# A change to a kernel

A Trainium2 kernel in raw Bass. Each change is traced through the code before it is run; then its result is given, and at the end why.

## The inputs

From the reference program:

~~~python
D_MODEL = 2048
BATCH = 1
SEQ = 256
DEPTH = 1
DEC_BATCH = 8
DEC_SEQ = 4
PAST_LEN = 1024
PAGE_SIZE = 128
MIX_WIDTH = D_MODEL
A_WIDTH = MIX_WIDTH // 2
A_GROUPS = 8
A_CH = A_WIDTH // A_GROUPS
A_CHUNK = 128
B_WIDTH = MIX_WIDTH - A_WIDTH
B_HEADS = 8
B_HEAD_DIM = B_WIDTH // B_HEADS
B_KV_HEADS = 2
B_GQA = B_HEADS // B_KV_HEADS
IDX_HEADS = 16
IDX_DIM = 64
TOPK_MAX = 256
Q_BLOCK = 128
REL_BUCKETS = 32
REL_MAX_DIST = 128
MEM_LEN = 256
MEM_HEADS = 4
MEM_HEAD_DIM = 128
MEM_WIDTH = MEM_HEADS * MEM_HEAD_DIM
N_GROUPS = 4
EXPERTS_PER_GROUP = 4
N_EXPERTS = N_GROUPS * EXPERTS_PER_GROUP
TOP_K_IN_GROUP = 2
EXPERT_FF = 512
EPS = 1e-6
IN_SIZES = (A_WIDTH, A_WIDTH, B_HEADS * B_HEAD_DIM, B_KV_HEADS * B_HEAD_DIM, B_KV_HEADS * B_HEAD_DIM, IDX_HEADS * IDX_DIM, IDX_DIM, IDX_HEADS)
IN_COLS = 2 * A_WIDTH + B_HEADS * B_HEAD_DIM + 2 * B_KV_HEADS * B_HEAD_DIM + IDX_HEADS * IDX_DIM + IDX_DIM + IDX_HEADS
kernel_name = 'hymba_gmlp_dsa_hmoe_decode_step'
~~~

The reference program's inputs, by name, type and shape:

~~~text
x_prompt: float32 [1, 256, 2048]
x_sample: float32 [8, 4, 2048]
cache_k: float32 [1, 80, 128, 2, 128]
cache_v: float32 [1, 80, 128, 2, 128]
cache_idx_k: float32 [1, 80, 128, 64]
cache_mem_k: float32 [1, 8, 256, 4, 128]
cache_mem_v: float32 [1, 8, 256, 4, 128]
page_table: int32 [8, 8]
mem_prompt: float32 [1, 256, 2048]
norm_mix: float32 [1, 2048]
w_in: float32 [1, 2048, 4688]
a_vnorm: float32 [1, 8, 128]
a_ws: float32 [1, 8, 128, 128]
a_b: float32 [1, 8, 128]
b_qnorm: float32 [1, 128]
b_knorm: float32 [1, 128]
rel_bias: float32 [32, 8]
w_out: float32 [1, 2048, 2048]
norm_mem: float32 [1, 2048]
mem_wq: float32 [1, 2048, 512]
mem_wk: float32 [1, 2048, 512]
mem_wv: float32 [1, 2048, 512]
mem_qnorm: float32 [1, 128]
mem_knorm: float32 [1, 128]
mem_wo: float32 [1, 512, 2048]
norm_ffn: float32 [1, 2048]
w_group: float32 [1, 2048, 4]
b_group: float32 [1, 4]
w_router: float32 [1, 2048, 16]
b_router: float32 [1, 16]
w_gate: float32 [1, 16, 2048, 512]
w_up: float32 [1, 16, 2048, 512]
w_down: float32 [1, 16, 512, 2048]
~~~

## The kernel

This version passes the check below. Parts that the changes do not touch are left out, as marked.

~~~python
import numpy as np
import concourse.bass as bass
from concourse import mybir
from contextlib import ExitStack
F32 = mybir.dt.float32
I32 = mybir.dt.int32
U32 = mybir.dt.uint32
ALU = mybir.AluOpType
ACT = mybir.ActivationFunctionType
AX = mybir.AxisListType
D = 2048
T = 256
NB, NS = 8, 4
R = NB * NS
NT = T + R
KT = D // 128
# ... lines 17 to 23 left out
CAP = 64
# ... lines 25 to 33 left out
NBLK = NBK + NOVF
# ... lines 35 to 38 left out
ROWS = (128, 128, R)
# ... lines 40 to 55 left out
def shape_constants():
    c = np.zeros((128, NCONST + NT), np.float32)
    def put(name, a):
        at, w = CONST_COLS[name]
        c[:a.shape[0], at:at + w] = a
# ... lines 61 to 94 left out
def decode_step(nc, consts, buckets, x_prompt, x_sample, cache_k, cache_v, cache_idx_k, cache_mem_k,
# ... lines 96 to 100 left out
    with ctx:
# ... lines 102 to 109 left out
        MSLOT = 4096
        ring = sb("ring", 6 * MSLOT)
        def slot(i):
            return ring[:, (i % NSLOT) * SLOT:(i % NSLOT + 1) * SLOT].rearrange("p (k n) -> p k n", k=4)
        cursor = [NSLOT * SLOT]
        def early(w):
            at = cursor[0]
            cursor[0] += w
            assert cursor[0] <= 6 * MSLOT
            return ring[:, at:at + w]
# ... lines 120 to 134 left out
        X = sb("X", 6144)
        hx = X[:, :].rearrange("p (t d) -> p t d", t=3)
# ... lines 137 to 140 left out
        NC = sb("NC", 2 * KT * NT)
        nT_ = NC[:, 0:KT * NT]
# ... lines 143 to 145 left out
        C_ = NC[:, KT * NT:2 * KT * NT]
        mixT = C_[:, :].rearrange("p (k t) -> p k t", k=KT)
        memT = C_[:, 0:4096].rearrange("p (k t) -> p k t", k=KT)
        XNN = sb("XNN", 4400 + 2048)
        XN = XNN[:, 0:4400]
# ... lines 151 to 153 left out
        hT2 = XNN[:, 0:KT * NT].rearrange("p (k t) -> p k t", k=KT)
        nT2 = mixT
        sq_sum, sq_tmp = XNN[:, 4608:4608 + NT], XNN[:, 4896:4896 + NT]
# ... lines 157 to 159 left out
        NAT = XNN[:, 4400:6448]
# ... lines 161 to 165 left out
        nine = sb("nine", MSLOT)
# ... lines 167 to 183 left out
        def cc(name, rows=128):
            at, w = CONST_COLS[name]
            return cst[0:rows, at:at + w]
        ident = cc("ident")
        PS = ctx.enter_context(nc.psum_tensor("PS", [128, 8, 512], F32))
        toep = dram("toep", [8, 128, 385])
        nsc = dram("nsc", [NT, D])
        xts = dram("xts", [128, KT * NT])
        sems = {}
        def S(name):
            if name not in sems:
                sems[name] = ctx.enter_context(nc.semaphore(name))
            return sems[name]
# ... lines 197 to 204 left out
        ITEM_OF = {(k, c): n for n, (k, c, _) in enumerate(ITEMS)}
        NITEM = len(ITEMS)
        N_OUT, N_MQ = ITEM_OF["out", 0], ITEM_OF["mq", 0]
# ... lines 208 to 290 left out
        PSF = PS[:, :, :].rearrange("p b n -> p (b n)")
        mvv = mv[:, :].rearrange("p (t c) -> p t c", t=2)
        mkTv = mkT[:, :].rearrange("p (h k) -> p h k", h=4)
        mqTv = mqT.rearrange("p (h t) -> p h t", h=4)
        SQv = SQ[:, :].rearrange("p (u k) -> p u k", u=4)
        UB = XN[:, 0:1024].rearrange("p (u k) -> p u k", u=4)
        PTU = XN[:, 3584:4096].rearrange("p (u c k) -> p u c k", u=2, c=2)
        PTU_m = X[:, 5632:6144].rearrange("p (u c k) -> p u c k", u=2, c=2)
        def mem_raw(b):
            return stageM[:, 1024 * b:1024 * b + 1024] if b < 4 else ring[:, 5 * MSLOT + 1024 * (b - 4):5 * MSLOT + 1024 * (b - 3)]
        def mem_keys(b):
            x = XN[:, 1024 * b:1024 * b + 1024] if b < 4 else C_[:, 1024 * (b - 4):1024 * (b - 3)] if b < 6 else \
                XNN[:, 5424:6448] if b == 6 else X[:, 4608:5632]
            return x.rearrange("p (h k) -> p h k", h=4)
        def mem_values(b):
            return mem_raw(b).rearrange("p (r c) -> p r c", r=2)
        PBm = XN[:, 0:256]
        PTm = XN[:, 256:512].rearrange("p (r k) -> p r k", r=2)
        m_rows = XN[:, 1024:2048]
# ... lines 310 to 318 stand in the diff
        NL = len(LOTS)
        def lot_of(wv, e, part):
            return wv[e, :, part * MSLOT:(part + 1) * MSLOT] if wv is down_v else wv[e, :, part, :]
        xg = nT_[:, 0:D].rearrange("p (b d) -> p b d", b=2)
        XT = C_[:, 1536:2560].rearrange("p (i h r) -> p i h r", i=8, h=2)
        XT2 = mkT[:, 0:1024].rearrange("p (i h r) -> p i h r", i=8, h=2)
        gain_x = gcol[:, 48:64].rearrange("p (h i) -> p i h", h=2).unsqueeze(3).broadcast_to([128, 8, 2, CAP])
        sg, hid = C_[:, 2560:3072], C_[:, 3072:3584]
        hT = C_[:, 3584:3840].rearrange("p (f r) -> p f r", f=4)
        hTs = C_[:, 4416:4416 + 4 * STRIP].rearrange("p (f r) -> p f r", f=4)
        sg_star, hid_star = SQ[:, 0:256], SQ[:, 256:512]
        ysb = XN[:, 0:2048].rearrange("p (b x) -> p b x", b=2)
        tabS = sb("tabS", NBLK, U32)
        tabF = small[:, 256:256 + 3 * NBLK]
        rnk, s32, l32, later = (small[:, 352 + 16 * i:368 + 16 * i] for i in range(4))
        strips = small[:, 416:424].rearrange("p (s b) -> p s b", s=2)
# ... lines 335 to 350 left out
        def rows_of(b):
            return XT2 if b == BSTAR + 1 else XT
# ... lines 353 to 358 left out
        hot0, rank0, passed0 = natS[:, 64:256].rearrange("p (t r) -> p t r", t=3), natS[:, 24:27], natS[:, 28:31]
# ... lines 360 to 364 left out
        NLOT = NEXP * NL
        HELD = [(NLOT - 2 + i) % NRING for i in range(2)]
        SPARE = [i for i in range(NRING) if i not in HELD][:NL]
        FREED = NLOT + NRING - 2
# ... lines 369 to 410 left out
        def _(sp):
            for t in range(2):
                sp.dma_start(hx[:, t, :], x_prompt[0, t * 128:(t + 1) * 128, :]).then_inc(S(f"x_in{t}"), 16)
            sp.dma_start(hx[0:R, 2, :], x_sample.rearrange("b s d -> (b s) d")).then_inc(S("x_in2"), 16)
            n = 0
            for kind, c, wv in ITEMS + [("wo", c, wo_v[:, :, c * 512:(c + 1) * 512]) for c in range(4)]:
                if (kind, c) == ("out", 2):
                    rw = routeW.rearrange("p (k n) -> p k n", k=KT)
                    sp.wait_ge(S("routew_zero"), 1)
                    for cols, w in ((rw[:, :, 0:4], w_group), (rw[:, :, 4:20], w_router)):
                        sp.dma_start(cols, w[0].rearrange("(k p) n -> p k n", p=128)).then_inc(S("routew_in"), 16)
                    for cols, b in ((routeB[:, 0:4], b_group), (routeB[:, 4:20], b_router)):
                        sp.dma_start(cols, bass.AP(b.tensor, 0, [[0, 128], [1, b.shape[1]]])).then_inc(S("routew_in"), 16)
                if n == 0:
                    sp.dma_start(W80, wv).then_inc(S("w80_in"), 16)
                    n = 4
                    continue
                for q in range(4 if kind != "wo" else 1):
                    if n >= 2 * NSLOT:
                        sp.wait_ge(S("ring_free"), n - NSLOT + 1)
                    sp.dma_start(slot(n)[:, :, 0:wv.shape[2]], wv[:, 4 * q:4 * q + 4, :])\
                        .then_inc(S(f"ring_in{n % NSLOT}"), 16)
                    n += 1
                    if n == 9:
                        sp.wait_ge(S("x_laid_v"), 4)
                        sp.wait_ge(S("x_laid_a"), 8)
                        sp.dma_start(xts, C_).then_inc(S("xT_saved"), 16)
                        for t in range(2):
                            sp.dma_start(memX[:, t, :], mem_prompt[0, t * 128:(t + 1) * 128, :]).then_inc(S(f"mem_in{t}"), 16)
            sp.wait_ge(S("stored_in6"), 16 * 5)
            for e in range(NEXP):
                expert = e
                if e == NFIXED:
                    sp.wait_ge(S("hot_ready"), 3)
                if e >= NFIXED:
# ... lines 446 to 451 stand in the diff
                    sp.dma_start(ring_at[lot % NRING], lot_of(wv, expert, part)).then_inc(S(f"moe_in{lot % NRING}"), 16)
            sp.wait_ge(S("route_ready"), 1)
            nov = sp.value_load(ids_nov, min_val=0, max_val=NOVF)
            sp.wait_ge(S("moe_free"), FREED)
            with sp.Fori(0, NOVF) as b:
                with sp.If(b < nov):
                    e = sp.value_load(ids[0:1, bass.ds(b + 91, 1)], min_val=0, max_val=NEXP - 1)
                    for i, (wv, part) in enumerate(LOTS):
                        sp.wait_ge(S("moe_free"), b * NL + (FREED - NL + i + 1))
                        sp.dma_start(ring_at[SPARE[i]], lot_of(wv, e, part)).then_inc(S(f"moe_in{SPARE[i]}"), 16)
            for n, (t, x) in enumerate(LAST):
                sp.wait_ge(S("y_ready"), n + 1)
                y, row = (y_prompt, t * 128) if t < 2 else (y_sample, 0)
                sp.dma_start(bass.AP(y.tensor, row * D + 512 * x, [[D, ROWS[t]], [1024, 2], [1, 512]]),
                             hx[0:ROWS[t], t, :].rearrange("p (h x c) -> p h x c", h=2, x=2)[:, :, x, :])\
                    .then_inc(S("y_stored"), 16)
            sp.wait_ge(S("y_stored"), 16 * len(LAST))
        @block.gpsimd
        def _(pool):
# ... lines 471 to 482 left out
            for j in range(13):
                if j == 3:
                    pool.wait_ge(S("ring_free"), 4 * N_OUT)
# ... lines 486 to 489 left out
                elif j < 12:
# ... lines 491 to 512 left out
            for t in range(3):
                pool.wait_ge(S("row_out"), 4 * t + 4)
                pool.dma_start(nsc[t * 128:t * 128 + ROWS[t], :], hx[0:ROWS[t], t, :]).then_inc(S("n_out"), 16)
# ... lines 516 to 518 left out
            def block_rows(b, buf, done):
                nc.gpsimd.indirect_dma_start(xg[:, buf, :], None, nsc.rearrange("t (h d) -> (t h) d", h=2),
                                             bass.IndirectOffsetOnAxis(ap=tabS[:, b:b + 1], axis=0),
                                             bounds_check=2 * NT - 1, oob_is_err=False).then_inc(S(done), 16)
            for b in range(1, NBK):
                if b >= 2:
                    pool.wait_ge(S("xt_ready"), b - 1)
                block_rows(b, b % 2, f"xg_in{b % 2}")
            pool.wait_ge(S("route_ready"), 1)
            nov = pool.value_load(ids_nov, min_val=0, max_val=NOVF)
            for b in range(NOVF):
                with pool.If(nov > b):
                    pool.wait_ge(S("xt_ready"), NBK + b)
                    block_rows(NBK + b, 1, "ov_x")
        @block.tensor
        def _(pe):
# ... lines 535 to 538 left out
            def first_rows():
                for t in range(3):
                    pe.wait_ge(S(f"x_in{t}"), 16)
                    for q in range(4):
# ... lines 543 to 547 left out
                        for i in range(4):
                            k = 4 * q + i
                            last = tr(PS[:, g % 8, 128 * i:128 * i + ROWS[t]], hx[0:ROWS[t], t, 128 * k:128 * k + 128],
                                      ident[0:ROWS[t], 0:ROWS[t]])
# ... lines 552 to 557 left out
            def row_scales():
                pe.wait_ge(S("rs_diag"), 2)
                for t in range(3):
                    last = mm(PS[:, 6, t * 128:t * 128 + ROWS[t]], ones_row[0:ROWS[t], :],
                              rs_diag[0:ROWS[t], t * 128:t * 128 + ROWS[t]], start=True, stop=True)
# ... lines 563 to 568 left out
            def products(n):
# ... lines 570 to 576 left out
                for q in range(4):
# ... lines 578 to 580 left out
                    for k in range(4):
                        kt = 4 * q + k
                        if n == 0:
# ... lines 584 to 587 left out
                            continue
# ... lines 589 to 600 left out
                    last.then_inc(S("ring_free"), 1)
# ... lines 602 to 606 left out
            def fold(n):
# ... lines 608 to 610 left out
                if n == 0:
                    for t in range(3):
                        last = tr(bank[0:ROWS[t], width * t:width * t + width], spart[0:width, t * 128:t * 128 + ROWS[t]],
# ... lines 614 to 723 left out
            def first_keys(b):
                pe.wait_ge(S("acc_out"), N_OUT - 1)
                for c in range(2):
                    for half in range(2):
# ... lines 728 to 730 left out
                        elif g >= 2:
# ... lines 732 to 763 left out
            def memory_rows():
                for t in range(2):
                    pe.wait_ge(S(f"mem_in{t}"), 16)
                    for q in range(4):
                        bank = group()
                        for i in range(4):
                            last = tr(bank[:, 128 * i:128 * i + 128], memX[:, t, 4 * q + i:D:KT], ident)
# ... lines 771 to 875 left out
            pe.nop().then_inc(S("moe_free"), 2)
            def turned(n, q, j, lhs, src, width=4):
# ... lines 878 to 886 left out
            for c in range(4):
                for q in range(4):
                    next_slot()
                    for j in range(4):
                        if c and q == 0:
                            pe.wait_ge(S("h_add"), 4 * (c - 1) + j + 1)
                        last = turned(N_OUT + c, q, j, None, mixT)
                        if q == 3 and j < 3:
                            last.then_inc(S("h_sum"), 1)
                    last.then_inc(S("ring_free"), 1)
# ... lines 897 to 915 left out
            for q in range(4):
                next_slot()
                pe.wait_ge(S("h_laid"), 4 * q + 4)
                for h in range(4):
                    last = turned(N_MQ, q, h, None, nT)
                    if q == 3 and h < 3:
                        last.then_inc(S("q_turned"), 1)
                    if q < 3 and h == 3:
                        last.then_inc(S("ring_free"), 1)
# ... lines 925 to 938 left out
            last.then_inc(S("ring_free"), 1)
# ... lines 940 to 1009 left out
            pe.nop().then_inc(S("moe_free"), 2)
            pe.wait_ge(S("unit_o_free"), len(UNITS_M))
            pe.nop().then_inc(S("moe_free"), 1)
            pe.wait_ge(S("m_laid"), 2)
            pe.wait_ge(S("routew_in"), 64)
            def router(c):
                pe.wait_ge(S("h_laid"), KT + 4 * c + 4)
                for j in range(4):
                    kt = 4 * c + j
                    last = mm(PS[32 * j:32 * j + 32, 6, 0:NT], routeW[:, 32 * kt:32 * kt + 32], nT2[:, kt, :],
                              start=c == 0, stop=c == 3)
                return last
            for c in range(4):
                next_slot()
                for j in range(4):
                    if c:
                        pe.wait_ge(S("h_add"), KT + 4 * (c - 1) + j + 1)
                    last = turned(N_MQ + 1 + c, 0, j, None, moT, 1)
                    if j < 3:
                        last.then_inc(S("h_sum"), 1)
                    if c and j == 1:
                        router(c - 1)
# ... lines 1032 to 1036 stand in the diff
            for t in range(3):
                for sq in (sq_sum, sq_tmp):
                    last = mm(PS[0:ROWS[t], 7, t:t + 1], sq[:, t * 128:t * 128 + ROWS[t]], cc("ones")[:, 0:1],
                              start=sq is sq_sum, stop=sq is sq_tmp)
            last.then_inc(S("h_sums"), 1)
            pe.wait_ge(S("r_sums_sb"), 1)
            for t in range(3):
                last = mm(PS[0:ROWS[t], 4, 20 * t:20 * t + 20], logitT[:, t * 128:t * 128 + ROWS[t]], cc("fold")[:, 0:20],
                          start=True, stop=True)
            last.then_inc(S("r_ready"), 1)
            def turn_rows(t):
                for q in range(4):
                    g = 4 * t + q
                    if g >= 4:
                        pe.wait_ge(S("row_out"), g - 3)
                    for i in range(4):
                        last = tr(PS[0:ROWS[t], q, 128 * i:128 * i + 128], hT2[:, 4 * q + i, t * 128:t * 128 + ROWS[t]], ident)
                    last.then_inc(S("row_turned"), 1)
            for t in range(3):
                turn_rows(t)
# ... lines 1057 to 1063 stand in the diff
            def slot_table(bank, a, z):
                for half in range(2):
                    for n in range(6):
                        rows = ROWS[n % 3]
                        last = mm(PS[64 * half:64 * half + 64, bank, 0:z - a], row_hot[0:rows, n, :], blk_tab[0:rows, n, a:z],
                                  start=n == 0, stop=n == 5)
                return last
            def keep_clock(n):
                for i in range(n):
# ... lines 1073 to 1085 stand in the diff
                    put = tr if i else mm
                    last = put(PS[:, i // 4, (i % 4) * 128:(i % 4) * 128 + 128], xg[:, k, i:D // 2:8], ident)
                return last
            def combine(k, s, banks):
                for half in range(2):
                    rows = slice(64 * half, 64 * half + 64)
                    if s < 4:
                        t, x = s // 2, s % 2
                        last = mm(PS[:, banks + half, :], slot_w[rows, k, 128 * t:128 * t + 128],
                                  ysb[rows, k, 512 * x:512 * x + 512], start=True, stop=True)
                    else:
                        for x in range(2):
                            last = mm(PS[32 * x:32 * x + 32, banks + half, :], slot_w[rows, k, T:NT],
                                      ysb[rows, k, 512 * x:512 * x + 512], start=True, stop=True)
                return last
            def combine_step(k, s):
                if s == 0:
                    if k < NFULL - 1:
                        pe.wait_ge(S("y_out_psum"), k + 1)
                    elif k == BSTAR:
# ... lines 1106 to 1113 left out
                    pe.wait_ge(S("y_out_psum"), b + (NFULL + 1))
                pe.wait_ge(S("comb_free"), b * NCOMB_OV + (NCOMB_IN + s))
                for half in range(2):
                    rows = slice(64 * half, 64 * half + 64)
                    last = mm(PS[:, 6 + half, :], slot_w[rows, 0, TOKENS[s // 2]:TOKENS[s // 2] + 128],
                              ysb[rows, 0, 512 * (s % 2):512 * (s % 2) + 512], start=True, stop=True)
                last.then_inc(S("comb"), 1)
            def lots_of(landed, g):
                return [landed(2 * g + half).rearrange("p (k n) -> p k n", k=8) for half in range(2)]
            def full_products(x, weights, kt):
                for half in range(2):
                    last = mm(PS[64 * half:64 * half + 64, 2, :], x[:, kt % 8, kt // 8, :], weights[half][:, kt % 8, :],
                              start=kt == 0, stop=kt == KT - 1)
                    yield last
            def strip_products(x, sub, bank, weights, kt):
                for c in range(4):
# ... lines 1130 to 1137 stand in the diff
                        weights = lots_of(landed, kt // 8)
# ... lines 1139 to 1144 stand in the diff
                    for kt in range(8 * g, 8 * g + 8):
                        if kt % 3 == 2:
                            between(kt // 3)
                        for last in full_products(XT, weights, kt):
                            pass
                    for kt in range(8 * g, 8 * g + 8):
                        for c, last in enumerate(strip_products(XT2, 0, 3, weights, kt)):
                            if kt % 8 == 7 and c % 2:
                                last.then_inc(S("moe_free"), 1)
            def light_gate_up(x, sub, landed, between):
                for kt in range(KT):
                    if kt % 3 == 2:
                        between(kt // 3)
                    if kt % 8 == 0:
                        weights = lots_of(landed, kt // 8)
                    for c, last in enumerate(strip_products(x, sub, 2, weights, kt)):
                        if kt % 8 == 7 and c % 2:
                            last.then_inc(S("moe_free"), 1)
# ... lines 1163 to 1174 left out
            def last_combine(t, x, banks):
                for half in range(2):
                    rows = slice(64 * half, 64 * half + 64)
                    last = mm(PS[0:ROWS[t], banks + half, :], slot_w[rows, (NBK - 1) % 2, t * 128:t * 128 + ROWS[t]],
# ... lines 1179 to 1191 left out
            def down(landed, bank=4, between=lambda: None):
                for q in range(2):
                    if q:
                        between()
                    w = landed(4 + q).rearrange("p (f n) -> p f n", f=2)
                    for f in range(2 * q, 2 * q + 2):
                        last = down_products(bank, w, f)
                    last.then_inc(S("moe_free"), 1)
            def star_down(landed):
                for q in range(2):
                    w = landed(4 + q).rearrange("p (f n) -> p f n", f=2)
                    for f in range(2 * q, 2 * q + 2):
                        down_products(4, w, f)
                    for f in range(2 * q, 2 * q + 2):
                        last = strip_down(1, w, f)
                    last.then_inc(S("moe_free"), 1)
            def light_down(bank, landed, done):
                for q in range(2):
                    w = landed(4 + q).rearrange("p (f n) -> p f n", f=2)
                    for f in range(2 * q, 2 * q + 2):
                        last = strip_down(bank, w, f)
                    done(last, q)
# ... lines 1214 to 1231 stand in the diff
                    slot_table(7, 0, 3 * NBLK).then_inc(S("route_sum"), 1)
            def gap(p):
                if p == 0:
                    return tables
                return lambda s: combine_step(COMBINED_IN[p], s) if p in COMBINED_IN and s < 4 else None
            for p in range(NEXP):
                b, sub = block_of(p), sub_of(p)
                if p == PSTAR:
                    pe.wait_ge(S("xt_laid"), BSTAR + 2)
                    star_gate_up(lots_at(p), gap(p))
                    pe.wait_ge(S("hidden"), PSTAR + 1)
                    hidden_t(2).then_inc(S("ht_ready"), 1)
                    combine_step(COMBINED_IN[p], 4)
                    pe.wait_ge(S("hidden"), PSTAR + 2)
                    strip_hidden_t(hid_star).then_inc(S("ht_ready"), 1)
# ... lines 1247 to 1255 stand in the diff
                    hidden_t().then_inc(S("ht_ready"), 1)
                    if p:
                        combine_step(p - 1, 4)
                    pe.wait_ge(S("ht_laid"), p + 1)
                    if p:
                        pe.wait_ge(S("y_out_psum"), p)
                    down(lots_at(p), between=(lambda: None) if p else (lambda: block_rows_t(1)))
                    continue
                light_gate_up(rows_of(b), sub, lots_at(p), gap(p))
                if sub and b + 1 < NBK:
                    pe.wait_ge(S("y_strips"), strips_before(p))
                    block_rows_t(b + 1)
                pe.wait_ge(S("hidden"), hidden_of(p))
                strip_hidden_t(hid).then_inc(S("ht_ready"), 1)
                if b + 1 == BSTAR and sub:
                    block_rows_t(BSTAR + 1)
                if p in COMBINED_IN:
                    combine_step(COMBINED_IN[p], 4)
                if p == NEXP - 1:
                    pe.wait_ge(S("route_ready"), 1)
                    pe.wait_ge(S("comb_free"), NCOMB_IN)
                    nov = pe.value_load(ids_nov, min_val=0, max_val=NOVF)
                    with pe.If(nov > 0):
                        with pe.Fori(0, NOVF) as o:
# ... lines 1280 to 1286 stand in the diff
                                pe.wait_ge(S("xt_laid"), o + (NBK + 1))
                                gate_up(landed, lambda s: None)
                                pe.wait_ge(S("hidden"), o + (NEXP + 2))
                                hidden_t(2).then_inc(S("ht_ready"), 1)
                                pe.wait_ge(S("ht_laid"), o + (NEXP + 2))
                                down(landed, 0)
                                for s in range(NCOMB_OV):
                                    combine_over(o, s)
                                pe.wait_ge(S("comb_free"), o * NCOMB_OV + (NCOMB_IN + NCOMB_OV))
                pe.wait_ge(S("ht_laid"), hidden_of(p))
                if p < NEXP - 1:
                    light_down(4 + sub, lots_at(p), lambda last, q: last.then_inc(S("moe_free"), 1))
                else:
                    light_down(4 + sub, lots_at(p), lambda last, q: last.then_inc(S("y_last"), 1))
            pe.wait_ge(S("y_strips"), 2 * (NLIGHT + 1))
            for n, (t, x) in enumerate(LAST[:4]):
# ... lines 1303 to 1311 left out
        def _(act):
# ... lines 1313 to 1320 left out
            def row_squares():
                for t in range(2):
# ... lines 1323 to 1325 left out
                    A(nT_[:, 0:D], hx[:, t, :], ACT.Square, accum_out=xss[:, t:t + 1]).then_inc(S("rowsq"), 1)
                for t in range(1, 3):
                    for q in range(4):
                        act.wait_ge(S("xr_ready"), 4 * t + q + 1)
                        rows = PS[:, (4 * t + q) % 8, :].rearrange("p (k t) -> p k t", k=4)[:, :, 0:ROWS[t]]
                        A(xT[:, 4 * q:4 * q + 4, t * 128:t * 128 + ROWS[t]], rows, ACT.Copy).then_inc(S("x_laid_a"), 1)
# ... lines 1332 to 1338 left out
            def evacuate(n):
                kind, c, _ = ITEMS[n]
                b, ps = n % 2, 3 * (n % 2)
                act.wait_ge(S("ring_free"), 4 * (n + 1))
# ... lines 1343 to 1359 left out
                elif kind == "mv":
# ... lines 1361 to 1383 left out
            def item_layout(n):
# ... lines 1385 to 1406 left out
                elif c in (4, 5):
# ... lines 1408 to 1490 left out
            act.preload_act_table(ACT.Square)
# ... lines 1492 to 1553 left out
            act.preload_act_table(ACT.Exp)
            for b in range(3, 8):
# ... lines 1556 to 1561 left out
                if b == 4:
                    act.wait_ge(S("s_max"), 1)
                    A(PB[:, 0, :], PSF[:, 0:NKEY], ACT.Exp, bias=st_neg[:, 0:1], accum_out=st_sum[:, 0:1])\
                        .then_inc(S("s_exp"), 1)
            g = 32
            for x in range(2):
                if x:
                    act.wait_ge(S("s_max"), 2)
                    A(PB[:, 1, :], PSF[:, 1536:1536 + NKEY], ACT.Exp, bias=st_neg[:, 1:2], accum_out=st_sum[:, 1:2])\
# ... lines 1571 to 1598 left out
            for h in range(4):
                if h < 3:
                    act.wait_ge(S("q_turned"), h + 1)
                else:
                    act.wait_ge(S("ring_free"), 4 * N_MQ + 4)
# ... lines 1604 to 1639 left out
                for h in range(4):
                    last = A(moT[:, h, T:NT].rearrange("p (b z q) -> p b z q", b=4, z=2)[:, :, z, :],
                             PS[:, 7 - z, 128 * h:128 * h + 128].rearrange("p (b z h q) -> p b z h q", b=4, z=2, h=4)[:, :, z, h, :],
                             ACT.Copy)
                last.then_inc(S("m_laid"), 1)
            for k in range(KT):
                act.wait_ge(S("h_add"), KT + k + 1)
                A(nT2[:, k, :], hT2[:, k, :], ACT.Copy, scale=gcol[:, 32 + k:33 + k]).then_inc(S("h_laid"), 1)
            act.wait_ge(S("r_sums"), 1)
            act.dma_start(iota_t, consts[:, NCONST:NCONST + NT]).then_inc(S("iota_in"), 16)
            A(logitT, PS[:, 6, 0:NT], ACT.Copy).then_inc(S("r_sums_sb"), 1)
            def rows_out(g):
                t, q = g // 4, g % 4
                act.wait_ge(S("row_turned"), g + 1)
                A(hx[0:ROWS[t], t, 512 * q:512 * q + 512], PS[0:ROWS[t], q, :], ACT.Copy).then_inc(S("row_out"), 1)
            for g in range(12):
# ... lines 1656 to 1664 stand in the diff
                act.wait_ge(S("moe_free"), NL * p + NRING + 4)
                A(sg[64:128, :], PS[0:64, 2, :], ACT.Silu, scale=tabF[0:64, at:at + 1]).then_inc(S("silu"), 1)
            def full_hidden(p, bank):
                act.wait_ge(S("ht_ready"), p + 1)
                A(hT, PS[:, bank, 0:256].rearrange("p (f r) -> p f r", f=4), ACT.Copy).then_inc(S("ht_laid"), 1)
            def strip_hidden(n):
                act.wait_ge(S("ht_ready"), n)
                A(hTs, PS[:, 3, 0:4 * STRIP].rearrange("p (f r) -> p f r", f=4), ACT.Copy).then_inc(S("ht_laid"), 1)
            def strip_rows(b, sub, bank):
                act.wait_ge(S("comb"), NCOMB * (b - 1))
                for x in range(2):
                    last = A(ysb[64 + STRIP * sub:64 + STRIP * sub + STRIP, b % 2, 512 * x:512 * x + 512],
                             PS[64 + 32 * x:96 + 32 * x, bank, :], ACT.Copy)
                last.then_inc(S("y_strips"), 1)
            for p in range(NEXP):
# ... lines 1680 to 1683 left out
                elif p == PSTAR:
                    full_silu(p)
                    A(sg_star[64:128, :], PS[0:64, 3, 0:256], ACT.Silu,
# ... lines 1687 to 1689 left out
                    act.wait_ge(S("moe_free"), NL * p + NRING + NL)
                    strip_rows(BSTAR + 1, 0, 1)
                else:
                    act.wait_ge(S("moe_free"), NL * p + NRING + 4)
                    A(sg[64:128, 0:256], PS[0:64, 2, 0:256], ACT.Silu,
                      scale=strips[0:64, sub, b + 1 - NFULL:b + 2 - NFULL]).then_inc(S("silu"), 1)
                    strip_hidden(hidden_of(p))
                    if p < NEXP - 1:
                        act.wait_ge(S("moe_free"), NL * p + NRING + NL)
# ... lines 1699 to 1701 left out
            with act.Fori(0, NOVF) as b:
                with act.If(b < nov):
                    act.wait_ge(S("moe_free"), b * NL + (FREED + 4))
                    act.wait_ge(S("ov_rs"), b + 1)
                    A(sg[64:128, :], PS[0:64, 2, :], ACT.Silu, scale=over_rs[0:64, :]).then_inc(S("silu"), 1)
# ... lines 1707 to 1713 left out
        def _(dve):
# ... lines 1715 to 1727 left out
            def first_rows():
# ... lines 1729 to 1736 left out
                own(STT(nT_[0:R, D:2 * D], hx[0:R, 2, :], 1.0, hx[0:R, 2, :], ALU.mult, ALU.mult, accum_out=xss[0:R, 2:3]))
# ... lines 1738 to 1741 left out
                rsqrt(xrs, rx, xss, 1.0 / D, rt)
                for t in range(3):
                    last = TS(rs_diag[0:ROWS[t], t * 128:t * 128 + ROWS[t]], ident[0:ROWS[t], 0:ROWS[t]], xrs[0:ROWS[t], t:t + 1],
# ... lines 1745 to 1764 left out
            def norm_item(n):
# ... lines 1766 to 1774 left out
                elif kind == "mk":
                    x = nat[:, b, :, :].rearrange("p t (g d) -> p (t g) d", d=128)
                    group_norm(x, 0, 8, bc(gh[:, 384:512], 1, [128, 8, 128])).then_inc(S("normed"), 1)
                elif c == 6:
# ... lines 1779 to 1783 left out
                elif c in (2, 3):
# ... lines 1785 to 1885 left out
            between = {7: (8,), 11: (9,), 15: (10, 11)}
            for u in range(16):
                own_unit(u)
                for n in between.get(u, ()):
# ... lines 1890 to 1892 left out
                if u not in between:
# ... lines 1894 to 1908 left out
            def sample_max(x):
                dve.wait_ge(S("s_logits"), x + 1)
                V.tensor_reduce(st_neg[:, x:x + 1], PSF[:, 1536 * x:1536 * x + NKEY], AXX, ALU.max, negate=True).then_inc(S("s_max"), 1)
# ... lines 1912 to 1926 left out
            def add_squares(h, k, stage):
                if k == 0:
                    own(TT(sq_sum, h, h, ALU.mult))
                elif k < KT - 2:
                    own(TT(sq_tmp, h, h, ALU.mult))
                    own(TT(sq_sum, sq_sum, sq_tmp, ALU.add))
                elif k == KT - 2:
# ... lines 1934 to 1939 left out
            for k in range(KT):
                if k % 4 < 3:
                    dve.wait_ge(S("h_sum"), k // 4 * 3 + k % 4 + 1)
                else:
                    dve.wait_ge(S("ring_free"), 4 * (N_OUT + k // 4 + 1))
# ... lines 1945 to 1949 left out
            rsqrt(h_rs, h_x, PS[:, 5, 0:34], 1.0 / D, h_t)
# ... lines 1951 to 1979 left out
            for u in range(len(UNITS_M) + 1):
                if u < len(UNITS_M):
# ... lines 1982 to 1985 left out
                    at = slice(u % 4, u % 4 + 1)
                    own(V.tensor_reduce(st_max[:, at], PS[:, u % 2, 0:256], AXX, ALU.max))
                    STT(st_neg[:, at], st_max[:, at], -1.0, q_rs[:, 4 * t + h:4 * t + h + 1], ALU.mult, ALU.mult)\
# ... lines 1989 to 1992 left out
                if v >= 0:
                    at = slice(v % 4, v % 4 + 1)
                    dve.wait_ge(S("unit_exp"), MU + v + 1)
                    own(V.reciprocal(st_inv[:, at], st_sum[:, at]))
                    TS(SQv[:, v % 4, :], SQv[:, v % 4, :], st_inv[:, at], None, ALU.mult).then_inc(S("unit_normed"), 1)
# ... lines 1998 to 2008 left out
            for k in range(KT):
                if k % 4 < 3:
                    dve.wait_ge(S("h_sum"), 12 + k // 4 * 3 + k % 4 + 1)
                else:
                    dve.wait_ge(S("ring_free"), 4 * (N_MQ + 1) + k // 4 + 1)
# ... lines 2014 to 2017 left out
            rsqrt(xrs, rx, PS[:, 7, 0:3], 1.0 / D, rt)
            dve.wait_ge(S("routew_in"), 64)
            dve.wait_ge(S("r_ready"), 1)
            for t in range(3):
                own(STT(LG[0:ROWS[t], t, :], PS[0:ROWS[t], 4, 20 * t:20 * t + 20], xrs[0:ROWS[t], t:t + 1], routeB[0:ROWS[t], :],
# ... lines 2023 to 2048 left out
            dve.wait_ge(S("route_sum"), 1)
# ... lines 2050 to 2052 left out
            TT(hot0, bc(cc("iota_r"), 1, [128, 3, CAP]), bc(rank0, 2, [128, 3, CAP]), ALU.is_equal).then_inc(S("hot_ready"), 1)
# ... lines 2054 to 2067 left out
            own(STT(over_row, under, float(CAP), limit, ALU.mult, ALU.subtract))
            own(TS(beyond, rnk, float(1 - NFULL), 0.0, ALU.add, ALU.max))
            own(TS(place, rnk, float(CAP), float(-ROW0), ALU.mult, ALU.add))
            own(STT(place, beyond, float(STRIP - CAP), place, ALU.mult, ALU.add))
            own(TT(place, place, later, ALU.add))
            own(STT(place, s32, BSTAR * CAP / STRIP, place, ALU.mult, ALU.add))
            own(TT(block_at, place, over_row, ALU.subtract))
            own(TT(near, rank, bc(limit, 1, [128, 3, 16]), ALU.is_lt))
            own(TT(far_row, rank, bc(over_row, 1, [128, 3, 16]), ALU.add))
            own(TT(near, near, bc(block_at, 1, [128, 3, 16]), ALU.mult))
            own(TT(far_row, far_row, near, ALU.add))
            own(TT(per_pick(picks3), per_pick(AA3), both(far_row), ALU.mult))
            own(V.tensor_reduce(e_val, picks3, AXX, ALU.add))
            own(TS(ids_slot, e_val, 1.0, float(ROW0), ALU.mult, ALU.add))
            own(TS(ids_blk, ids_slot, 6, None, ALU.logical_shift_right))
            own(TS(ids_slot, ids_slot, CAP - 1, None, ALU.bitwise_and))
# ... lines 2084 to 2091 stand in the diff
                x = [128, 2, 3, NBLK]
                return TT(per_pick(out), per_pick(blk_hot), ap.unsqueeze(1).unsqueeze(3).broadcast_to(x), ALU.mult)
            own(by_token(blk_tok, cc("tok")))
            own(by_token(blk_rs, xrs))
            dve.wait_ge(S("r_exp"), 1)
            own(V.tensor_reduce(r_sum, RX[:, :, 0:4], AXX, ALU.add))
            own(STT(r_sum, RX[:, :, 4], 1.0, r_sum, ALU.add, ALU.mult))
            own(V.reciprocal(w_tok[:, 0:3], r_sum))
            own(TT(w_tok[:, 3:6], RX[:, :, 4], w_tok[:, 0:3], ALU.mult))
            TT(blk_wgt, blk_hot, bc(w_tok, 2, [128, 6, NBLK]), ALU.mult).then_inc(S("hot_ready"), 1)
            own(STT(at_place, later[0:1, :], 1.0 / (CAP + STRIP), rnk[0:1, :], ALU.mult, ALU.add))
            own(STT(at_place, s32[0:1, :], PSTAR / STRIP, at_place, ALU.mult, ALU.add))
            own(TT(who, bc(at_place, 1, [1, 16, 16]), bc(cc("iota_e", 1), 2, [1, 16, 16]), ALU.is_equal))
# ... lines 2105 to 2111 stand in the diff
            dve.wait_ge(S("iota_in"), 16)
            def slot_weights(k, token, weight):
                return TS(slot_w[:, k, :], iota_t, token, weight, ALU.is_equal, ALU.mult)
            def add_rows(s, banks=6):
                t, x = s // 2, s % 2
                if s < 4:
                    out = hx[:, t, :].rearrange("p (h x c) -> p h x c", h=2, x=2)[:, :, x, :]
                    return TT(out, out, PS[:, banks:banks + 2, :], ALU.add)
                for x in range(2):
                    out = hx[0:R, 2, :].rearrange("p (h x c) -> p h x c", h=2, x=2)[:, :, x, :]
                    last = TT(out, out, PS[32 * x:32 * x + 32, banks:banks + 2, :], ALU.add)
                return last
            def combined(k, steps):
                for s in steps:
                    dve.wait_ge(S("comb"), NCOMB * k + s + 1)
                    add_rows(s).then_inc(S("comb_free"), 1)
# ... lines 2128 to 2143 left out
            def full_hidden(p):
                dve.wait_ge(S("silu"), p + 1)
                at = 2 * NBLK + block_of(p)
                STT(hid[64:128, :], PS[64:128, 2, :], tabF[64:128, at:at + 1], sg[64:128, :],
                    ALU.mult, ALU.mult).then_inc(S("hidden"), 1)
            def full_rows(p):
                dve.wait_ge(S("moe_free"), NL * p + NRING + NL)
                V.tensor_copy(ysb[:, block_of(p) % 2, :], PSF[:, 2048:3072]).then_inc(S("y_out_psum"), 1)
# ... lines 2152 to 2156 left out
            def next_rows(b, x):
                dve.wait_ge(S("xt_ready"), b + 1)
                lay_rows(x).then_inc(S("xt_laid"), 1)
            for p in range(NEXP):
# ... lines 2161 to 2165 left out
                if p < NFULL - 1:
# ... lines 2167 to 2169 left out
                    next_rows(p + 1, XT)
                    full_rows(p)
                elif p == PSTAR:
# ... lines 2173 to 2179 left out
                else:
# ... lines 2181 to 2189 left out
                    if p < NEXP - 1:
                        dve.wait_ge(S("moe_free"), NL * p + NRING + NL)
                        strip_rows(b, sub, 4 + sub)
            nov = dve.value_load(ids_nov, min_val=0, max_val=NOVF)
            with dve.Fori(0, NOVF) as b:
                with dve.If(b < nov):
                    dve.wait_ge(S("xt_ready"), b + (NBK + 1))
                    lay_rows().then_inc(S("xt_laid"), 1)
# ... lines 2198 to 2202 left out
                    dve.wait_ge(S("moe_free"), b * NL + (FREED + NL))
                    V.tensor_copy(ysb[:, 0, :], PSF[:, 0:1024]).then_inc(S("y_out_psum"), 1)
                    for s in range(NCOMB_OV):
# ... lines 2206 to 2208 left out
                        else:
                            out = hx[0:R, 2, :].rearrange("p (h x c) -> p h x c", h=2, x=2)[:, :, s - 4, :]
# ... lines 2211 to 2214 left out
            for n, (t, x) in enumerate(LAST):
                dve.wait_ge(S("last_comb"), min(n, 4) + 1)
                out = hx[0:ROWS[t], t, :].rearrange("p (h x c) -> p h x c", h=2, x=2)[:, :, x, :]
# ... lines 2218 to 2223 left out
_OUTS = [(1, T, D), (NB, NS, D), (1, 1, T, 2, 128), (1, 1, T, 2, 128), (1, 1, T, 64), (1, 1, 256, 4, 128),
# ... lines 2225 to 2242 left out
~~~

## The check

Each version is built for the chip and then run in the instruction-level simulator with its race detector on. The run must end, and the outputs must be finite and agree with the reference within bounds. A version can fail by a data race, a semaphore race, a deadlock, NaN or inf, wrong values, a read of memory that it has not written, or a refusal by the build. The simulator fills memory that was never written with NaN and refuses most reads of bytes that still belong to an earlier tile.

## Change 1, to the kernel above

~~~diff
--- before.py
+++ after.py
@@ -310,9 +310,12 @@
         KEYCUT = ((0, 512), (512, 1024), (1024, NKEY))
         AXX = AX.X
         WHERE = (3, 4, 5, 2, 0, 1)
-        ring_at = [ring[:, MSLOT * i:MSLOT * (i + 1)] for i in WHERE] + [XNN[:, 2352:2352 + MSLOT], NC[:, D:D + MSLOT]]
+        ring_at = [ring[:, MSLOT * i:MSLOT * (i + 1)] for i in WHERE] + [NC[:, D:D + MSLOT], XNN[:, 2352:2352 + MSLOT]]
         ring_at.insert(4, nine[:, :])
         NRING = len(ring_at)
+        QUARTERED = (NRING, NRING + 1)
+        def landings(lot):
+            return 16 * (lot // NRING + 1 + 3 * (lot % NRING in [x % NRING for x in QUARTERED] and lot >= NRING))
         gate_v, up_v = (w[0].rearrange("e (h p k) n -> e p h (k n)", h=2, p=128) for w in (w_gate, w_up))
         down_v = w_down[0].rearrange("e (p k) n -> e p (k n)", p=128)
         LOTS = [(w, h) for h in range(2) for w in (gate_v, up_v)] + [(down_v, q) for q in range(2)]
@@ -446,7 +449,27 @@
                     expert = sp.value_load(ids_order[:, e:e + 1], min_val=0, max_val=NEXP - 1)
                 for i, (wv, part) in enumerate(LOTS):
                     lot = NL * e + i
-                    sp.wait_ge(S("moe_free"), lot + 1)
+                    if lot == QUARTERED[0]:
+                        for q in range(4):
+                            if q < 3:
+                                sp.wait_ge(S("quarter_free"), q + 1)
+                            for x in QUARTERED:
+                                wx, px = LOTS[x - NL * e]
+                                if q == 3:
+                                    sp.wait_ge(S("moe_free"), x + 1)
+                                sp.dma_start(ring_at[x % NRING][:, MSLOT // 4 * q:MSLOT // 4 * (q + 1)],
+                                             lot_of(wx, expert, px)[:, MSLOT // 4 * q:MSLOT // 4 * (q + 1)])\
+                                    .then_inc(S(f"moe_in{x % NRING}"), 16)
+                    if lot in QUARTERED:
+                        continue
+                    if lot in (5, 6):
+                        sp.wait_ge(S("ring_free"), 4 * (N_MQ + 1) + 2 * (lot - 4))
+                    elif lot == 7:
+                        sp.wait_ge(S("r_sums"), 1)
+                    elif lot == 8:
+                        sp.wait_ge(S("row_turned"), 12)
+                    else:
+                        sp.wait_ge(S("moe_free"), lot + 1)
                     if lot == 4:
                         sp.wait_ge(S("stored_mv0"), 16)
                     sp.dma_start(ring_at[lot % NRING], lot_of(wv, expert, part)).then_inc(S(f"moe_in{lot % NRING}"), 16)
@@ -1032,7 +1055,7 @@
                 last.then_inc(S("ring_free"), 1)
                 ring_n[0] += 1
             router(3).then_inc(S("r_sums"), 1)
-            pe.nop().then_inc(S("moe_free"), 2)
+            pe.nop().then_inc(S("moe_free"), 4)
             pe.wait_ge(S("h_squares"), 4)
             for t in range(3):
                 for sq in (sq_sum, sq_tmp):
@@ -1057,7 +1080,6 @@
             pe.wait_ge(S("picked"), 1)
             for at, lhs, a, z in ((0, "rank", 0, 48), (16, "ones", 0, 32), (32, "ones", 0, 16)):
                 last = mm(PS[:, 5, at:at + z - a], cc(lhs), AS[:, :, :].rearrange("p t e -> p (t e)")[:, a:z], start=at == 0, stop=at == 32)
-            last.then_inc(S("moe_free"), 2)
             for t in range(3):
                 last = mm(PS[:, 5, 48:64], cc("ones"), AS[:, t, :], start=t == 0, stop=t == 2)
             last.then_inc(S("route_sum"), 1)
@@ -1073,13 +1095,15 @@
                     mm(PS[:, 6, :], ident, cst[:, 128:640], start=True, stop=True)
             pe.wait_ge(S("row_out"), 12)
             pe.wait_ge(S("hot_ready"), 1)
-            for x in range(2):
-                for t in range(3):
-                    for half in range(2):
-                        at = half * 1024 + x * 512
-                        last = mm(PS[64 * half:64 * half + 64, 2 + x, :], hot0[0:ROWS[t], t, :], hx[0:ROWS[t], t, at:at + 512],
-                                  start=t == 0, stop=t == 2)
-                last.then_inc(S("route_sum"), 1)
+            for g in range(4):
+                for i in range(2 * g, 2 * g + 2):
+                    for h in range(2):
+                        for t in range(3):
+                            last = mm(PSF[:, 128 * i + 64 * h:128 * i + 64 * h + 64],
+                                      hx[0:ROWS[t], t, D // 2 * h + i:D // 2 * (h + 1):8], hot0[0:ROWS[t], t, :],
+                                      start=t == 0, stop=t == 2)
+                if g % 2:
+                    last.then_inc(S(("first_turned", "xt_ready")[g // 2]), 1)
             keep_clock(1)
             def rows_t(k):
                 for i in range(8):
@@ -1130,8 +1154,10 @@
                     last = mm(PS[32 * c:32 * c + 32, bank, 0:256], x[:, kt % 8, kt // 8, STRIP * sub:STRIP * sub + STRIP],
                               weights[c // 2][:, kt % 8, 256 * (c % 2):256 * (c % 2) + 256], start=kt == 0, stop=kt == KT - 1)
                     yield last
-            def gate_up(landed, between):
+            def gate_up(landed, between, quarters=False):
                 for kt in range(KT):
+                    if quarters and kt == 4:
+                        pe.wait_ge(S("xt_laid"), 1)
                     if kt % 3 == 2:
                         between(kt // 3)
                     if kt % 8 == 0:
@@ -1139,6 +1165,8 @@
                     for last in full_products(XT, weights, kt):
                         if kt % 8 == 7:
                             last.then_inc(S("moe_free"), 1)
+                    if quarters and kt in (1, 3, 5):
+                        last.then_inc(S("quarter_free"), 1)
             def star_gate_up(landed, between):
                 for g in range(2):
                     weights = lots_of(landed, g)
@@ -1214,18 +1242,13 @@
             def lots_at(p):
                 def landed(i):
                     lot = NL * p + i
-                    pe.wait_ge(S(f"moe_in{lot % NRING}"), 16 * (lot // NRING + 1))
+                    pe.wait_ge(S(f"moe_in{lot % NRING}"), landings(lot))
                     return ring_at[lot % NRING]
                 return landed
             def block_rows_t(b):
-                if b:
-                    pe.wait_ge(S(f"xg_in{b % 2}"), 16 * ((b + 1) // 2))
-                    pe.wait_ge(S("xt_laid"), b)
-                else:
-                    pe.wait_ge(S("row_out"), 14)
+                pe.wait_ge(S(f"xg_in{b % 2}"), 16 * ((b + 1) // 2))
+                pe.wait_ge(S("xt_laid"), b)
                 rows_t(b % 2).then_inc(S("xt_ready"), 1)
-            block_rows_t(0)
-            keep_clock(1)
             def tables(s):
                 if s == 2:
                     pe.wait_ge(S("hot_ready"), 2)
@@ -1247,9 +1270,12 @@
                     pe.wait_ge(S("ht_laid"), PSTAR + 2)
                     star_down(lots_at(p))
                     continue
-                pe.wait_ge(S("xt_laid"), b + 1)
+                if p:
+                    pe.wait_ge(S("xt_laid"), b + 1)
+                else:
+                    pe.wait_ge(S("first_laid"), 1)
                 if p < NFULL - 1:
-                    gate_up(lots_at(p), gap(p))
+                    gate_up(lots_at(p), gap(p), quarters=p == 0)
                     if p:
                         block_rows_t(p + 1)
                     pe.wait_ge(S("hidden"), p + 1)
@@ -1280,7 +1306,7 @@
                             with pe.If(o < nov):
                                 def landed(i):
                                     lots = len(range(SPARE[i], NLOT, NRING))
-                                    pe.wait_ge(S(f"moe_in{SPARE[i]}"), o * 16 + 16 * (lots + 1))
+                                    pe.wait_ge(S(f"moe_in{SPARE[i]}"), o * 16 + landings(SPARE[i] + NRING * lots))
                                     return ring_at[SPARE[i]]
                                 pe.wait_ge(S("ov_x"), o * 16 + 16)
                                 rows_t(1).then_inc(S("xt_ready"), 1)
@@ -1656,9 +1682,7 @@
                 rows_out(g)
             act.wait_ge(S("r_shifted"), 1)
             A(RX, RX, ACT.Exp).then_inc(S("r_exp"), 1)
-            for x in range(2):
-                act.wait_ge(S("route_sum"), x + 2)
-                A(xg[:, 0, 512 * x:512 * x + 512], PS[:, 2 + x, :], ACT.Copy).then_inc(S("row_out"), 1)
+            act.preload_act_table(ACT.Silu)
             act.wait_ge(S("tab_ready"), 2)
             def full_silu(p):
                 at = 2 * NBLK + block_of(p)
@@ -2084,8 +2108,10 @@
             def lay_rows(x=XT):
                 return TT(x, PSF[:, 0:1024].rearrange("p (i h r) -> p i h r", i=8, h=2), gain_x, ALU.mult)
             dve.wait_ge(S("gcol_in"), 16)
-            dve.wait_ge(S("xt_ready"), 1)
-            lay_rows().then_inc(S("xt_laid"), 1)
+            for x, turned, laid in ((0, "first_turned", "first_laid"), (1, "xt_ready", "xt_laid")):
+                dve.wait_ge(S(turned), 1)
+                TT(XT[:, 4 * x:4 * x + 4, :, :], PS[:, x, :].rearrange("p (i h r) -> p i h r", i=4, h=2),
+                   gain_x[:, 4 * x:4 * x + 4, :, :], ALU.mult).then_inc(S(laid), 1)
             own(TT(blk_hot, bc(cc("iota_r")[:, 0:NBLK], 1, [128, 6, NBLK]), bc(ids_blk, 2, [128, 6, NBLK]), ALU.is_equal))
             own(TT(row_hot, bc(cc("iota_r"), 1, [128, 6, CAP]), bc(ids_slot, 2, [128, 6, CAP]), ALU.is_equal))
             def by_token(out, ap):
@@ -2105,7 +2131,7 @@
             own(TT(who, who, bc(cc("iota_e", 1), 1, [1, 16, 16]), ALU.mult))
             own(V.tensor_reduce(at_place, who, AXX, ALU.add))
             V.tensor_copy(ids_order, at_place).then_inc(S("hot_ready"), 1)
-            dve.wait_ge(S("route_sum"), 4)
+            dve.wait_ge(S("route_sum"), 2)
             TS(tabS[:, :], PS[:, 7, 0:NBLK], 2.0, cc("half"), ALU.mult, ALU.add).then_inc(S("tab_ready"), 1)
             V.tensor_copy(tabF, PS[:, 7, 0:3 * NBLK]).then_inc(S("tab_ready"), 1)
             dve.wait_ge(S("tab_ready"), 2)
~~~

### Trace

1. Hunks in order.
 - `ring_at`: the last two landing areas swap. With `WHERE` of six and `nine` inserted at 4, NRING = 9. Index 7 becomes `NC[:, D:D+MSLOT]`, index 8 `XNN[:, 2352:6448]`. `QUARTERED` = (9, 10), and `landings` is added.
 - SP: lots 9 and 10 arrive in quarters behind `quarter_free`; lots 5 to 8 get other gates.
 - PE: the nop after `router(3)` gives `moe_free` 4, not 2; the 2 after the rank matmuls go.
 - PE: the hot gather into banks 2 and 3 becomes a direct transposed gather into banks 0 and 1, signalling `first_turned` and `xt_ready`.
 - PE: `gate_up` gets `quarters`; `landings` is used in two waits; `block_rows_t(0)` and a `keep_clock(1)` go; `first_laid` is waited for.
 - ACT: the two copies into `xg` go; a Silu table preload comes.
 - DVE: `lay_rows` for block 0 becomes two halves; the `route_sum` wait becomes 2.

2. Slots for lots 0 to 14 (NL = 6). Lot 0 → ring slot 3, 1 → 4, 2 → 5, 3 → 2, 4 → `nine`, 5 → ring 0, 6 → ring 1, 7 → NC[2048:6144], 8 → XNN[2352:6448]. Lots 9 and 10 reuse indices 0 and 1, freed by expert 0's lots 0 and 1, its two gate/up lots for kt 0..7. `lots_of(landed, g)` takes lots 2g and 2g+1, so the pair agrees.

3. Do quarters match kt? A lot is "p h k n" with 8 kt of 512 columns, 4096 in all. A quarter is 1024 columns, two kt. `quarter_free` rises after kt 1, 3 and 5, by the last matmul, and matmuls complete in program order. Quarter q waits for q+1: q=0 after kt 1. For q=3 the gates are `moe_free` >= 10 and 11. Passing code used the same `lot + 1`, and kt 7 yields two increments, one per half. The baseline at that point must be 9.

4. `moe_free` baseline. The old increments before the experts include 2, 2, 1, then 2 after the router and 2 after the rank matmuls: 9 in all, equal to NRING. New: 2+2+1+4 = 9. Expert 0's first increments make 10 and 11, so step 3 closes. ACT waits `NL*p + NRING + 4`, also consistent.

5. Which lots start under the changed gates? Lots 0..4 wait for `moe_free` 1..5, all before the router. Lots 5 and 6 hold ring slots 0 and 1 in MSLOT units, which the small slots of `SLOT` used. The gate is `ring_free` 4*(N_MQ+1)+2 and +4. DVE uses `4 * (N_MQ + 1) + k // 4 + 1` for the moT loop's c, so +2 means c = 0,1 done and +4 all four done.
 Question: does c = 0,1 clear ring slot 0? `slot(i)` is `(i % NSLOT)*SLOT`. SLOT is 4*512 = 2048 by the `k=4` and 512-column slices, so MSLOT holds two slots. NSLOT's line is left out. The wo slots are the last four loaded; n starts at 4 and the total is 4 + 4*(NITEM-1) + 4 = 4*NITEM + 4. If NSLOT is 4, wo slots are 0..3: c 0,1 fill ring[0:4096] and c 2,3 ring[4096:8192]. `WHERE` puts slots 0 and 1 last and `lot` 3 at slot 2 behind an early `moe_free`, which fits NSLOT = 4. The gates fit, and the old gate (after router(3)) was merely later.

6. `ring_free` as a semaphore: can other increments meet the wait? It is raised by PE alone, in order, and the last value is 4*(N_MQ+1)+4. SP waits for +2 then +4. Sound.

7. Lot 7: NC[2048:6144] behind `r_sums` >= 1. `nT_` is NC[0:KT*NT] = 4608 columns, `C_` begins at 4608, and `nT2` is `mixT`, `C_` itself. So the lot covers nT[2048:4608] and C_[0:1536].
 Readers of `nT2` are the router matmuls, done when `r_sums` fires. ACT writes nT2; router waits `h_laid`, so those are done. `memT` and `mem_keys(4)` on C_ are earlier. nT's last named reader is the mq `turned`, earlier. `XT` begins at C_[1536], just past. `moT`'s definition is left out; PE's moT matmuls precede the router's last in order. The old lot 7 was XNN behind the same nop, and old lot 8 was NC behind a later one, after the rank matmuls. So NC arrives earlier now.
 What reads C_[0:1536] or nT between `r_sums` and the old point? `logitT`, `LG`, `AS`, `RX` and the like have left-out definitions. The printed `xg` is nT_[0:2048], below the lot. That the old lot 7's gate was the nop after router(3), which a PE nop may pass before completion, shows `r_sums` is a stronger gate.

8. Lot 8: XNN[2352:6448] behind `row_turned` >= 12. hT2 is XNN[0:4608] and the row transposes are its last PE readers; the twelfth `row_turned` closes them. sq_sum at 4608:4896 and sq_tmp at 4896:5184 are read by the matmuls before `h_sums`, earlier in PE order. DVE's last writes of them precede `h_squares`, which PE waits for. ACT's nT2 copies of hT2 precede `h_laid`, which the router waits for.
 `ysb` is XN[0:2048], below 2352, and hT2's other DVE reads are the squares. Under the old order lot 7 had XNN behind the nop after router(3), yet the transposes of hT2 came afterwards. How could that pass? Old index 7 waited for `moe_free` >= 8, reached after 5 + 2 = 7 plus the rank matmul's 2, and old lots 5 and 6 had the first 2. So it was after the transposes. The new gate is earlier but covers them.
 Does anything else live at XNN[2352:6448]? `PTU` and `mem_keys` belong to earlier phases. NAT (4400:6448) is the natS kind of area only if a left-out line says so; `natS` holds hot0, rank0 and passed0, and its line is not printed. Old lot 7's DMA started after `picked`, with nothing ordering it against the write of `hot0`, so hot0 cannot sit inside XNN[2352:] without a race in the passing code.

9. SP order. Lots go out in order: expert 0 takes 0..5, expert 1 takes 6..11, where the test at lot 9 covers both 9 and 10. Is e >= NFIXED for e = 1? If so, SP would wait `hot_ready` 3 before lot 6. NFIXED is left out; either way lots 6, 7, 8 then wait for things PE reaches without them: PE's expert 0 uses lots 0..5 alone, and `hot_ready` 3 hangs on DVE alone. `lot_of(wx, expert, px)` with `wx, px = LOTS[x - NL*e]` gives e = 1 and indices 3 and 4: (up, h 1) and (down, q 0). Slicing a [128, 4096] pattern by columns is legal: gate_v[e, :, part, :] is p × (k n), and down_v[e, :, part*MSLOT...] likewise. The rearrange "(h p k)" makes k n adjacent, so columns are contiguous.

10. Landing counts. Index 0: lot 0 gives 16, lot 9 four DMAs, 80 in all. `landings(9)` = 16*(1+1+3) = 80; lot 18 = 16*(2+1+3) = 96; lot 0 = 16. Index 2: lot 11 → 32. Several DMAs share one semaphore, but the wait is for the full total, so no partial fill meets it. Lot 18's DMA waits `moe_free` 19, after PE consumed lot 9. Overflow: `lots = len(range(SPARE[i], NLOT, NRING))`, so SPARE + 9*lots is the next lot; landings gives 16*(lots+1+3 where quartered). With SPARE[i] in 0 or 1 the term holds. Correct.

11. The DMA quarter q=0..2 writes columns that other kt quarters are not touching, and PE reads of those quarters are done. With q=3 the wait is `moe_free` 10 for x=9 and 11 for 10. Deadlock? Lots 6..8 come earlier and are gated by things before the experts, so no cycle. PE's expert 0 waits lots 0..5 only.

12. The new gather. Per i in 0..7 and h: PSF[:, 128i+64h : +64], lhsT = hx[0:rows, t, 1024h+i : 1024(h+1) : 8], 128 columns, rhs = hot0[0:rows, t, :] (64 columns). Output [128, 64]; M = 128, K = 128/128/32. Group i spans bank i//4: i 0..3 bank 0, i 4..7 bank 1. g=0,1 fill bank 0, and `if g % 2` signals at g=1 `first_turned` and g=3 `xt_ready`. Each start/stop group over t is contiguous in issue, and a later `start` clears bits but not data; finished groups keep theirs.
 The old path: xg rows [64h + r], columns of the half, then transposed with xg[:, k, i:1024:8] into 128i + (64h+r). Element [p, 128i+64h+r] = x[r, 1024h + 8p + i]. New: lhsT column p is hx column 1024h + i + 8p. Identical.

13. Banks 0 and 1 before: `turn_rows` used banks 0..3, evacuated by ACT; PE waits `row_out` 12 first. `row_out` reached 14 before and now 12; `block_rows_t(0)`'s wait for 14 is removed, and `hx` is read after `row_out` 12. Pool's waits use 4t+4 ≤ 12. hx writers later: DVE's adds behind `comb` and `last_comb`, after PE.
 `hot_ready` 1 gives hot0.

14. DVE halves: x=0 reads PS[:, 0, :] as (i=4, h=2, r=64) = 512, times gain_x[:, 0:4], writing XT[:, 0:4]. One PSUM input, legal. x=1 reads bank 1 behind `xt_ready` >= 1. Bank 0 being read while PE writes bank 1 is a different bank. What writes bank 0 or 1 next? `block_rows_t(1)` waits `xt_laid` 1, which comes after both halves in DVE order; `keep_clock` writes bank 6. `xt_laid` counts remain 1 for block 0, `xt_ready` 1. Pool's b=2 waits `xt_ready` 1, to write xg[:, 0, :]: that half of `xg` is no longer used by block 0. Block 1 writes xg[:, 1, :].
 XT = C_[1536:2560] writes versus readers: nT2 and mixT occupy C_, but `first_turned` follows the router on PE. Lot 7's C_ part ends at 1536. XT's own layout: kt%8 = i, kt//8 = h. kt 0..3 needs i 0..3, closed by `first_laid`; at kt = 4 PE waits `xt_laid` 1; kt 8..11 also after it. Good.

15. `gate_up` p=0: bank 2 gets full_products. Old bank 2 had the hot gather copies; now last user is `rows_out` of q = 2, closed by `row_out` 12. `between` is `tables`: s==2 waits `hot_ready` 2, whose DVE producer comes after lay_rows and `r_exp`. That ACT needs `r_shifted` only. s = kt//3: 0 at kt 2, 1 at kt 5, 2 at kt 8. No cycle with `xt_laid`: DVE lays half 1 after `xt_ready`, which PE already issued.
 `tables` writes slot_table into bank 7 and raises `route_sum`.

16. `route_sum` count: rank matmuls 1, the two hot increments removed, slot_table 1: total 2. The DVE wait 4 becomes 2. ACT's old waits x+2 are removed. DVE's other printed wait is 1. Does another piece of `tables` raise it? The kernel prints `tables` whole; only the slot_table call raises it. Old total 1+2+1 = 4 agrees.

17. ACT: removing the copies leaves `preload_act_table(ACT.Silu)`, the form used at `ACT.Square` and `ACT.Exp`, after the Exp of RX. `act.wait_ge(tab_ready, 2)` follows; PSUM copies between are Copy, which each set contains per the Trainium skill's activation page.
 Old `row_out` 14 has no remaining waiter printed.

18. The removed `last.then_inc` on the rank matmuls: DVE reads bank 5 on `route_sum` 1, given by the later matmuls. Kept.
 Now the early `moe_free` 9 by a nop, which does not wait for completion: who waits for 6..9? SP's lots 5..8 no longer do. ACT waits 13 and up, PE-matmul raised. SP for lot 9 onward waits 10. PE nop and matmul both increment from one engine; sums at 10 need matmuls of expert 0. Closed.

19. Bank 6 and 7 neighbours: keep_clock(1) into bank 6 follows ACT's logitT copy, which `r_sums_sb` closes. One keep_clock is dropped, harmless.

20. SP ordering of lots 5..8 versus `r_sums`: that semaphore rises by 1 once, and ACT also waits for it; waits do not consume. In the race detector, `r_sums` gives SP knowledge of PE up to router(3), but lot 7 overwrites bytes ACT wrote (nT2) and DVE wrote; PE's observed waits on `h_laid` carry that. For lot 8, DVE's last reads of hT2 and sq, and ACT's reads of hT2, precede `h_squares` and `h_laid`, which PE waited for. DVE's `rsqrt(xrs, rx, PS[:,7..])` scratch placements (`rx`, `rt`) are left out.

21. Weighing. The riskiest new access is lot 7's earlier write over NC[2048:6144], behind `r_sums` instead of the rank matmuls, closed as far as printed by `router(3).then_inc(S("r_sums"), 1)` as nT2's last reader. Next is lot 8 behind `row_turned` 12, closed by the last hT2 transpose. Small route tensors with left-out definitions remain a doubt, a race if one lies in those bytes. Counts, banks, layout and quarters all agree. The forecast is that it passes.

Verdict before the run: it passes the check (chance of passing: 77 in 100).

### Result

The version passed the check. It also gave the right result on a Trainium2 chip.

## Why change 1 passed

A near version failed with a data race:

~~~text
RaceCondition: Single-core race (core 0)
WRITE(ring) without proper synchronization with prior op READ(ring) which is PE instruction #1703, but this WRITE is only synchronized with PE instructions through #1702. The current op is SDMA packets on HWDGE queue of SP (qSPDynamicHW) engines 0,1,2,3,4,5,6,7,8,9,10,11,12,13,14,15 (#84 on engine 0).
Prior Instruction I-3208 :  PE Matmult wait:S[h_add]>=17 out=[dt.float32@PS_set:[[4096, 128], [1, 288]]] in=[dt.float32@NC_set:[[9216, 128], [1, 288]], dt.float32@ring_set+2048:[[24576, 128], [1, 128]]] start_tensor_calc=True stop_tensor_calc=False tile_size=(128, 128) tile_position=(0, 0) 
[cut]
~~~

From that version to this one:

~~~diff
--- before.py
+++ after.py
@@ -463,5 +463,12 @@
                     if lot in QUARTERED:
                         continue
-                    sp.wait_ge(S("moe_free"), lot + 1)
+                    if lot in (5, 6):
+                        sp.wait_ge(S("ring_free"), 4 * (N_MQ + 1) + 2 * (lot - 4))
+                    elif lot == 7:
+                        sp.wait_ge(S("r_sums"), 1)
+                    elif lot == 8:
+                        sp.wait_ge(S("row_turned"), 12)
+                    else:
+                        sp.wait_ge(S("moe_free"), lot + 1)
                     if lot == 4:
                         sp.wait_ge(S("stored_mv0"), 16)
@@ -1048,8 +1055,6 @@
                 last.then_inc(S("ring_free"), 1)
                 ring_n[0] += 1
-                if c == 1:
-                    pe.nop().then_inc(S("moe_free"), 1)
             router(3).then_inc(S("r_sums"), 1)
-            pe.nop().then_inc(S("moe_free"), 2)
+            pe.nop().then_inc(S("moe_free"), 4)
             pe.wait_ge(S("h_squares"), 4)
             for t in range(3):
@@ -1073,5 +1078,4 @@
             for t in range(3):
                 turn_rows(t)
-            pe.nop().then_inc(S("moe_free"), 1)
             pe.wait_ge(S("picked"), 1)
             for at, lhs, a, z in ((0, "rank", 0, 48), (16, "ones", 0, 32), (32, "ones", 0, 16)):
~~~

The likeliest break was reusing a lot's bytes while PE still reads them. Lot 5 lands in `ring[0:4096]`, which holds the weights of passes c = 0 and 1 of the moT loop.

In the near version that lot waited for `moe_free` 6: 5, plus 1 from `pe.nop()` at `if c == 1:`. The message names the unprotected read: the matmul waiting `h_add>=17` (16 + 4·0 + 0 + 1, so c = 1, j = 0), reading `ring_set+2048`. The PSUM page of the Trainium skill gives the rule: a nop's increment fires once earlier instructions are dispatched, not completed. PE's earlier waits there vouch only for c = 0, which fits "only synchronized with PE instructions through #1702".

Now lots 5 and 6 wait for `ring_free` at `4 * (N_MQ + 1) + 2 * (lot - 4)`, raised by the last matmul of c = 1 and c = 3. Lots 7 and 8 wait for `r_sums` and `row_turned`, also attached to matmuls. The nop's 4 now only brings the count to 9.

In the original kernel the nop was harmless for the ring: `router(3)` first waits for `h_laid` 32, which follows `h_add` and DVE's `ring_free` wait on c = 3.

The trace in hindsight. Steps 5 to 8 and 18 decided it. Step 7's "The old lot 7 was XNN behind the same nop" is false: lot 7 waited for 8, and 2+2+1+2 gives 7, so the rank matmuls' increment freed it. Step 7's last sentence rests on the same error, and the "later one" it names for old lot 8 was that same matmul increment, not a nop. Step 8 repeats the claim in its second paragraph, then recounts it rightly. Step 9's "`hot_ready` 3 hangs on DVE alone" is false: before that increment DVE waits for PE's `first_turned` and `xt_ready` and for ACT's `r_exp`; none of these needs lots 6 to 8, so the conclusion stands. Step 5's "merely later" misses why a new gate was needed: a nop placed earlier vouches for no matmul in flight. Step 5 guessed NSLOT; the message puts c = 1 at ring+2048, as assumed. Steps 7, 8 and 20 left open where small tensors and scratch lie (left-out lines); the pass shows no conflict there on the schedule run.

To carry over. When a DMA's wait over bytes that TensorE reads is moved earlier, check that the semaphore is raised by the last reading matmul, by a later one or by a drain after it, or that whatever else raises it, a nop included, stands behind a wait implying that matmul finished.
